# A change to a kernel

A Trainium2 kernel in raw Bass. Each change is traced through the code before it is run; then its result is given, and at the end why.

## The inputs

From the reference program:

~~~python
D_MODEL = 1024
BATCH = 1
SEQ = 256
DEPTH = 2
CHUNK = 64
Q_BLOCK = 128
HEAD_DIM = 64
RMS_EPS = 1e-6
A_HEADS = 4
A_V_DIM = 2 * HEAD_DIM
B_HEADS = 8
IDX_HEADS = 4
IDX_DIM = HEAD_DIM
TOPK_MAX = 256
C_HEADS = D_MODEL // HEAD_DIM
C_LEFT_CHUNKS = 8
C_BAND = (C_LEFT_CHUNKS + 1) * CHUNK
C_REL_CLIP = 128
T5_BUCKETS = 32
T5_MAX_DIST = 1024
T5_HEADS = A_HEADS + B_HEADS
N_GROUPS = 4
EXPERTS_PER_GROUP = 8
N_EXPERTS = N_GROUPS * EXPERTS_PER_GROUP
EXPERT_TOPK = 2
D_EXPERT = D_MODEL // 2
N_EVEN = (DEPTH + 1) // 2
N_ODD = DEPTH // 2
AB_WIDTHS = (A_HEADS * 2 * HEAD_DIM, A_HEADS * 2 * HEAD_DIM, A_HEADS * A_V_DIM,
             B_HEADS * HEAD_DIM, HEAD_DIM, HEAD_DIM, IDX_HEADS * IDX_DIM, IDX_DIM, IDX_HEADS)
AB_SPLITS = tuple(sum(AB_WIDTHS[:i + 1]) for i in range(len(AB_WIDTHS) - 1))
AB_IN = sum(AB_WIDTHS)
AB_OUT = A_HEADS * A_V_DIM + B_HEADS * HEAD_DIM
NEG = -1e30
kernel_name = "hybrid_chunk_causal_diff_dsa_band_hmoe"
def setup_inputs(seed: int = 0) -> dict:
    key = jax.random.key(seed)
    ks = jax.random.split(key, 20)
    f32 = jnp.float32
    def nrm(k, shape, fan_in):
        return jax.random.normal(k, shape, f32) * (fan_in ** -0.5)
    def gain(k, shape):
        return 1.0 + 0.02 * jax.random.normal(k, shape, f32)
    return {
        "x": jax.random.normal(ks[0], (BATCH, SEQ, D_MODEL), f32),
        "t5_bias": 0.2 * jax.random.normal(ks[1], (T5_BUCKETS, T5_HEADS), f32),
        "ln_mix": gain(ks[2], (DEPTH, D_MODEL)),
        "ln_ffn": gain(ks[3], (DEPTH, D_MODEL)),
        "ln_final": gain(ks[4], (D_MODEL,)),
        "ab_w_in": nrm(ks[5], (N_EVEN, D_MODEL, AB_IN), D_MODEL),
        "ab_w_out": nrm(ks[6], (N_EVEN, AB_OUT, D_MODEL), AB_OUT),
        "diff_lambda": 0.1 * jax.random.normal(ks[7], (N_EVEN, 4, HEAD_DIM), f32),
        "diff_subln": gain(ks[8], (N_EVEN, A_V_DIM)),
        "c_w_in": nrm(ks[9], (N_ODD, D_MODEL, 3 * C_HEADS * HEAD_DIM), D_MODEL),
        "c_w_out": nrm(ks[10], (N_ODD, C_HEADS * HEAD_DIM, D_MODEL), C_HEADS * HEAD_DIM),
        "c_rel_bias": 0.2 * jax.random.normal(ks[11], (N_ODD, 2 * C_REL_CLIP + 1, C_HEADS), f32),
        "moe_w_rg": nrm(ks[12], (DEPTH, D_MODEL, N_GROUPS), D_MODEL),
        "moe_b_rg": 0.01 * jax.random.normal(ks[13], (DEPTH, N_GROUPS), f32),
        "moe_w_re": nrm(ks[14], (DEPTH, D_MODEL, N_EXPERTS), D_MODEL),
        "moe_b_re": 0.01 * jax.random.normal(ks[15], (DEPTH, N_EXPERTS), f32),
        "moe_w_gate": nrm(ks[16], (DEPTH, N_EXPERTS, D_MODEL, D_EXPERT), D_MODEL),
        "moe_w_up": nrm(ks[17], (DEPTH, N_EXPERTS, D_MODEL, D_EXPERT), D_MODEL),
        "moe_w_down": nrm(ks[18], (DEPTH, N_EXPERTS, D_EXPERT, D_MODEL), D_EXPERT),
    }
def setup_inputs(seed=0):
    import zlib
    import numpy as np
    out = dict(_drawn_inputs(seed))
    spreads = {}
    factors = {'ln_final': 2.867, 'moe_b_rg': 7.136, 'moe_b_re': 2.922}
    for name, (base, spread) in spreads.items():
        noise = np.random.default_rng([zlib.crc32(name.encode()), seed]).standard_normal(out[name].shape)
        drawn = base * np.exp(spread * noise) if base else spread * noise
        out[name] = __import__('jax').numpy.asarray(drawn.astype(out[name].dtype))
    for name, factor in factors.items():
        out[name] = (out[name] * factor).astype(out[name].dtype)
    return out
~~~

## The kernel

This version passes the check below. Parts that the changes do not touch are left out, as marked.

~~~python
from contextlib import ExitStack
import numpy as np
import concourse.bass as bass
from concourse import mybir
FP32 = mybir.dt.float32
INT32 = mybir.dt.int32
ALU = mybir.AluOpType
ACT = mybir.ActivationFunctionType
AX = mybir.AxisListType
P = 128
SEQ, D, DEPTH = 256, 1024, 2
NT = SEQ // P
NK = D // P
CHUNK = 64
EPS = 1e-6
A_HEADS, B_HEADS, C_HEADS, IDX_HEADS, HD = 4, 8, 16, 4, 64
A_V = 2 * HD
TOPK = SEQ // 4
SCALE = HD ** -0.5
BUCKETS = 32
NEG = -1e30
GONE = -3e38
LAM_INIT = 0.8 - 0.6 * 1.0
GROUPS, PER_GROUP, TOP_EXPERTS = 4, 8, 2
EXPERTS = GROUPS * PER_GROUP
F = D // 2
NF = F // P
ROUTES = GROUPS + EXPERTS
CW = 256
AB_IN = 2500
A_CHUNKS = -(-AB_IN // CW)
C_CHUNKS = 3 * D // CW
IN_CHUNKS = (A_CHUNKS, C_CHUNKS)
IN_WIDTH = (AB_IN, 3 * D)
SLOT_W = NK * CW
OUT_CHUNKS = D * NK // SLOT_W
KPC = NK // OUT_CHUNKS
AT_ONCE = 2
SLOTS = P // AT_ONCE
PAIRS = EXPERTS // AT_ONCE
MAX_PASSES = SEQ // SLOTS
PEELED = 2
LAST = 3
PICKED = SEQ * TOP_EXPERTS
UP_CHUNKS = 4
KPU = NK // UP_CHUNKS
CHUNKS = 2 * UP_CHUNKS + NF
BL = SEQ + P - 1
BW = BL + 1
PICKS = NT * AT_ONCE
UNITS = 16
ATT = 3
FLUSH = 4
PLACES = CHUNKS + OUT_CHUNKS
IN_BIAS = C_HEADS * SEQ // SLOT_W
SPARE = 2
ONCE = 1 + IN_BIAS + 1 + SPARE
ROUND = PLACES // (PLACES - CHUNKS)
def once(i, c):
    return c - OUT_CHUNKS if i == 1 and 0 <= c - OUT_CHUNKS < ONCE else None
def place_of(i, c):
    return (i * CHUNKS + c - (ONCE if (i, c) >= (1, OUT_CHUNKS) else 0)) % PLACES
def signal_of(i, c):
    p = place_of(i, c)
    return p if i < 2 else p - p % 2
def loads(layer, i, c):
    p = signal_of(i, c)
    mixer = p < IN_CHUNKS[layer] or p >= CHUNKS
    return mixer + sum(once(*n) is None and signal_of(*n) == p and (n[0] < 2 or place_of(*n) == p) for n in
                       [divmod(m, CHUNKS) for m in range(i * CHUNKS + c + 1)])
def left_at(p):
    return ROUND * CHUNKS - 1 - max(m for m in range(ROUND * CHUNKS) if once(*divmod(m, CHUNKS)) is None
                                    and place_of(*divmod(m, CHUNKS)) == p)
def used_before(i, c):
    p = place_of(i, c)
    return 1 + max(m for m in range(i * CHUNKS + c) if once(*divmod(m, CHUNKS)) is None and place_of(*divmod(m, CHUNKS)) == p)
def unit_of(layer, u):
    g, qt, j = u // 4, u // 2 % 2, u % 2
    kind = "c" if layer else ("b", "b", "a", "a")[g]
    return kind, 2 * (g if layer else g % 2) + j, qt, P * (qt + 1)
ORDER = ([8, 9, 6, 7, 0, 2, 4, 1, 3, 5], [8, 0, 4, 1, 5, 9, 2, 6, 10, 3, 7, 11])
BY_DVE = ([8, 9, 1, 3], [4, 1, 9, 6, 3, 11])
STEP_AFTER = ([(0, 3), (2, 1), (2, 3), (4, 0), (4, 1), (4, 3), (1, 0), (1, 1), (1, 3), (3, 0), (3, 1), (3, 3),
               (5, 0), (5, 1), (5, 3)],
              [(1, 1), (1, 3), (5, 1), (5, 3), (2, 1), (2, 3), (6, 1), (6, 3), (3, 0), (3, 2), (7, 0), (7, 3),
               (11, 0), (11, 1), (11, 3)])
SPREAD_AFTER = (6, 0)
INDEX_AFTER = {(6, 1): 0, (6, 2): 1, (6, 3): 2, (7, 0): 3}
def events(layer):
    out, step = [], 0
    for pos, c in enumerate(ORDER[layer]):
        for quarter in range(4):
            out.append(("tile", pos, quarter))
            if quarter == 3:
                out.append(("copy", pos, None))
            if layer == 0:
                if (c, quarter) == SPREAD_AFTER:
                    out.append(("spread", None, None))
                if (c, quarter) in INDEX_AFTER:
                    out.append(("index", INDEX_AFTER[c, quarter], None))
            if (c, quarter) in STEP_AFTER[layer]:
                out.append(("step", step, None))
                step += 1
    return out + [("step", n, None) for n in range(step, UNITS + FLUSH)]
OUT_ORDER = ([4, 5, 6, 7, 0, 1, 2, 3], [0, 1, 2, 3, 4, 5, 6, 7])
EARLY = 4
OUT_BANK = (6, 7, 4, 5)
GATHER_BANK = ((0, 1, 2, 3), (6, 7, 4, 5))
PER_BANK = 2
AREA = SLOTS * (AT_ONCE + 1)
COPIES = AT_ONCE * NT
FIRST_COPIES = NK // PER_BANK * COPIES
Y_BANK = (0, 1, 4, 5)
def output_due(n):
    return n >= FLUSH and (n - FLUSH) % 2 == 1
def by_dve(layer, pos):
    return ORDER[layer][pos] in BY_DVE[layer]
def copies(layer, pos):
    return sum(by_dve(layer, n) == by_dve(layer, pos) for n in range(pos + 1))
def build(nc, x, x_turned, gain0, t5, ln_mix, ln_ffn, ln_final, ab_in, ab_out, lam, subln, c_in, c_out, rel,
          w_rg, b_rg, w_re, b_re, w_gate, w_up, w_down, consts, hot_t5, hot_rel, out):
    ctx = ExitStack()
    with ctx:
        def sb(name, shape, dt=FP32):
            return ctx.enter_context(nc.sbuf_tensor(name, shape, dt))
        def sem(name):
            return ctx.enter_context(nc.semaphore(name))
        def per_layer(name):
            return [sem(f"{name}{l}") for l in range(DEPTH)]
        places = sb("places", [P, PLACES, SLOT_W])
        spare_places = sb("spare_places", [P, SPARE, SLOT_W])
        h = sb("h", [P, NT, D])
# ... lines 133 to 135 left out
        gain_att = sb("gain_att", [P, D + ATT * 2 * SEQ])
# ... lines 137 to 142 left out
        PS = ctx.enter_context(nc.psum_tensor("PS", [P, 8, 512], FP32))
        bounce = nc.dram_tensor("bounce", [DEPTH, C_HEADS, BW], FP32, kind="Internal")
        wo = places[:, CHUNKS:PLACES, :].rearrange("p c (k n) -> p c k n", n=D)
        xn = acts[:, 0:NT * D].rearrange("p (t n) -> p t n", t=NT)
        xT = acts[:, NT * D:2 * NT * D].rearrange("p (k n) -> p k n", k=NK)
# ... lines 148 to 153 left out
        before = kon[:, 2 * P:3 * P]
        ones = kon[:, 3 * P:4 * P]
        def at(base, *shape):
            n = int(np.prod(shape))
            ap = mix[:, base:base + n]
            if len(shape) == 2:
                ap = ap.rearrange("p (a b) -> p a b", b=shape[1])
            if len(shape) == 3:
                ap = ap.rearrange("p (a b c) -> p a b c", b=shape[1], c=shape[2])
            return ap
# ... lines 164 to 220 left out
        def place(p):
            return places[:, p, :]
        def whole(i, c):
            n = once(i, c)
            if n is None:
                return place(place_of(i, c))
            if n <= IN_BIAS:
                return raw[:, (n - 1) * SLOT_W:n * SLOT_W]
            if n == IN_BIAS + 1:
                return gain_att[:, 0:SLOT_W]
            return spare_places[:, n - IN_BIAS - 2, :]
        def slot(i, c, e):
            w = SLOT_W // AT_ONCE
            return at((5120, 1536)[e], w) if once(i, c) == 0 else whole(i, c)[:, e * w:(e + 1) * w]
        s_x, s_kon, s_half = [sem(f"x_in{t}") for t in range(NT)], sem("consts_in"), sem("half_set")
        s_tab, s_lamin = sem("tables_in"), sem("lambda_in")
# ... lines 237 to 241 left out
        s_gain, s_ss, s_ms, s_rs, s_xn = sem("gain_in"), sem("squares"), sem("mean_sq"), sem("rstd"), sem("normed")
        s_turn, s_td, s_ta = sem("turned"), sem("turned_dve"), sem("turned_act")
        s_place = [[sem(f"loaded{l}_{p}") for p in range(PLACES)] for l in range(DEPTH)]
        s_once = [sem(f"once_{n}") for n in range(ONCE)]
        s_proj, s_pa, s_pd = per_layer("projected"), per_layer("proj_act"), per_layer("proj_dve")
        s_is, s_ir, s_drop = sem("index_scores"), sem("index_relu"), sem("selection")
# ... lines 248 to 256 left out
        s_go = per_layer("routed")
        s_used = per_layer("chunks_used")
        s_now, s_pk, s_pw = per_layer("columns_copied"), sem("picked"), per_layer("pick_weighted")
        s_wt, s_base = sem("weights_known"), sem("bases_known")
# ... lines 261 to 268 left out
        def raw_rows(l, heads):
            return bass.AP(bounce, l * C_HEADS * BW, [[1, P], [BW, heads], [1, SEQ]])
        block = ctx.enter_context(nc.Block())
        def proj_dst(l, c):
            if l == 0:
                return [qkA[:, 0:2], qkA[:, 2:4], qkA[:, 4:6], qkA[:, 6:8], vA[:, :, 0:CW], vA[:, :, CW:2 * CW],
                        qB[:, 0:2], qB[:, 2:4], kqi[:, 0:2], kqi[:, 2:4]][c]
            return qkC[:, 2 * c:2 * c + 2] if c < 8 else vC[:, :, (c - 8) * CW:(c - 7) * CW]
        @block.sync
        def _(sp):
            def first_loads():
                rows = place(0).rearrange("p (k n) -> p k n", n=CW)
                for half in range(2):
                    ks = slice(half * NK // 2, (half + 1) * NK // 2)
                    sp.dma_start(x_raw[:, ks], x_turned[:, ks]).then_inc(s_xt[half], 16)
                    sp.dma_start(rows[:, ks], in_v[0][ORDER[0][0], :, ks]).then_inc(s_half0 if half else s_place[0][0], 16)
                for t in range(NT):
                    sp.dma_start(h[:, t, :], x[0, t * P:(t + 1) * P, :]).then_inc(s_x[t], 16)
                w_in(0, 1)
                sp.dma_start(kon[:, :], consts).then_inc(s_kon, 16)
                w_in(0, 2)
                w_in(0, 3)
            def w_in(l, pos):
                c = ORDER[l][pos]
                n = min(CW, IN_WIDTH[l] - c * CW)
                dst = place(pos).rearrange("p (k n) -> p k n", n=CW)[:, :, 0:n]
                sp.dma_start(dst, in_v[l][c, :, :, 0:n]).then_inc(s_place[l][pos], 16)
            def first_small():
                sp.dma_start(lamb, lam[0:1].broadcast_to((P, 4, HD))).then_inc(s_lamin, 16)
                sp.dma_start(sublnb, subln[0:1].broadcast_to((P, A_V))).then_inc(s_lamin, 16)
            def router_in(l):
                if l == 0:
                    for k in range(DEPTH):
                        sp.dma_start(br[:, k, 0:GROUPS], b_rg[k:k + 1].broadcast_to((P, GROUPS))).then_inc(s_br, 16)
                        sp.dma_start(br[:, k, GROUPS:ROUTES], b_re[k:k + 1].broadcast_to((P, EXPERTS))).then_inc(s_br, 16)
                sp.dma_start(wr[:, :, 0:GROUPS], w_rg[l].rearrange("(k p) g -> p k g", k=NK)).then_inc(s_wr[l], 16)
                sp.dma_start(wr[:, :, GROUPS:ROUTES], w_re[l].rearrange("(k p) g -> p k g", k=NK)).then_inc(s_wr[l], 16)
            def w_out(l, c):
                sp.dma_start(wo[:, c], out_v[l][c]).then_inc(s_place[l][CHUNKS + c], 16)
            def block_of(c):
                if c < 2 * UP_CHUNKS:
                    return (w_gate, c) if c < UP_CHUNKS else (w_up, c - UP_CHUNKS)
                return w_down, c - 2 * UP_CHUNKS
            def chunk(l, pair, i, c):
                n = once(i, c)
                signal = s_place[l][place_of(i, c)] if n is None else s_once[n]
                src, j = block_of(c)
                if n == 0:
                    w = SLOT_W // AT_ONCE
                    for e in range(AT_ONCE):
                        sp.dma_start(slot(i, c, e), src[l, pair, j // 2, :, j % 2, e * w:(e + 1) * w]).then_inc(signal, 16)
                    return
                sp.dma_start(whole(i, c), src[l, bass.ds(pair, 1), j // 2, :, j % 2].rearrange("o p n -> p (o n)")).then_inc(signal, 16)
            def two_chunks(l, pair, i, c):
                src, j = block_of(c)
                p = place_of(i, c)
                dst = places[:, p:p + 2, :].rearrange("p c n -> p (c n)")
                sp.dma_start(dst, src[l, bass.ds(pair, 1), j // 2].rearrange("o p c n -> p (o c n)")).then_inc(s_place[l][p], 16)
            for l in range(DEPTH):
                if l == 0:
                    first_loads()
                    first_small()
                    sp.wait_ge(s_vecsb, 2)
                    sp.dma_start(bounce.ap()[0, 0:A_HEADS + B_HEADS], rows_t5).then_inc(s_vecout, 16)
                    sp.dma_start(bounce.ap()[1], rows_rel).then_inc(s_vecout, 16)
                    sp.wait_ge(s_vecout, 32)
                    sp.dma_start(bias[:, 0:A_HEADS + B_HEADS, :], raw_rows(0, A_HEADS + B_HEADS)).then_inc(s_z[0], 16)
                for c in range(0 if l else 4, IN_CHUNKS[l]):
                    if l:
                        sp.wait_ge(s_used[0], trips * CHUNKS - left_at(c))
                    w_in(l, c)
                if l:
                    sp.dma_start(bias[:, :, :], raw_rows(1, C_HEADS)).then_inc(s_z[1], 16)
                router_in(l)
                for c in range(OUT_CHUNKS):
                    if l:
                        sp.wait_ge(s_used[0], trips * CHUNKS - left_at(CHUNKS + c))
                    w_out(l, c)
                for c in range(CHUNKS):
                    if c < IN_CHUNKS[l]:
                        sp.wait_ge(s_proj[l], c + 1)
                    chunk(l, 0, 0, c)
                for c in range(OUT_CHUNKS + ONCE - SPARE, OUT_CHUNKS + ONCE):
                    chunk(l, 1, 1, c)
                sp.wait_ge(s_lo, UNITS * l + UNITS)
                if l == 0:
                    sp.wait_ge(s_ssa, 3 * 4)
                for c in range(OUT_CHUNKS + 1, OUT_CHUNKS + 1 + IN_BIAS):
                    chunk(l, 1, 1, c)
                for m in range(OUT_CHUNKS):
                    sp.wait_ge(s_od[l], 3 + m + 1)
                    chunk(l, 1, 1, m)
                sp.wait_ge(s_xn, 5 * l + 3)
                chunk(l, 1, 1, OUT_CHUNKS + 1 + IN_BIAS)
                sp.wait_ge(s_ss, 2 * (2 * l + 1) + 2)
                chunk(l, 1, 1, OUT_CHUNKS)
                for c in range(OUT_CHUNKS + ONCE, CHUNKS):
                    sp.wait_ge(s_used[l], used_before(1, c))
                    chunk(l, 1, 1, c)
                for i in range(2, ROUND):
                    for c in range(0, CHUNKS, 2):
                        sp.wait_ge(s_used[l], used_before(i, c + 1))
                        two_chunks(l, i, i, c)
                sp.wait_ge(s_go[l], 1)
                trips = sp.snap(sp.value_load(more_passes[0:1, 0:1], min_val=0, max_val=MAX_PASSES - 1) * PAIRS + PAIRS)
                with sp.Fori(0, trips // ROUND - 1) as g:
                    for i in range(ROUND, 2 * ROUND):
                        for c in range(0, CHUNKS, 2):
                            sp.wait_ge(s_used[l], g * (ROUND * CHUNKS) + used_before(i, c + 1))
                            two_chunks(l, (g * ROUND + i) % PAIRS, i, c)
            for q in range(2 * NT):
                t, cols = q // 2, slice(q % 2 * D // 2, (q % 2 + 1) * D // 2)
                sp.wait_ge(s_xn, DEPTH * 5 - 2 + q + 1)
                sp.dma_start(out[0, t * P:(t + 1) * P, cols], xn[:, t, cols]).then_inc(s_final, 16)
            sp.wait_ge(s_final, 16 * 2 * NT)
        @block.gpsimd
        def _(pool):
            pool.memset(half, -0.5).then_inc(s_half, 1)
            def rstd_of(n, t):
                pool.wait_ge(s_ss, 2 * n + t + 1)
                pool.tensor_scalar(rstd[:, t:t + 1], ss[:, t:t + 1], 1.0 / D, EPS, ALU.mult, ALU.add).then_inc(s_ms, 1)
                pool.wait_ge(s_ms, 2 * n + t + 1)
                pool.tensor_tensor(rstd[:, t:t + 1], rstd[:, t:t + 1], half[:, 0:1], ALU.pow).then_inc(s_rs, 1)
            def carry_waits(site):
                pool.tensor_tensor(spare[:, site:site + 1], half[:, 0:1], half[:, 0:1], ALU.mult)
            pool.wait_ge(s_half, 1)
            for t in range(NT):
                rstd_of(0, t)
            for l in range(DEPTH):
                if l == 0:
                    for n in range(4):
                        cols = slice(2 * n, 2 * n + 2)
                        pool.wait_ge(s_ssa, 3 * n + 3)
                        pool.tensor_scalar(rsa[:, cols], ssa[:, cols], 1.0 / A_V, EPS, ALU.mult, ALU.add).then_inc(s_msa, 1)
                        pool.wait_ge(s_msa, n + 1)
                        pool.tensor_tensor(rsa[:, cols], rsa[:, cols], half[:, 0:2], ALU.pow).then_inc(s_rsa, 1)
                        pool.wait_ge(s_rsa, 2 * n + 1)
                        ya = xn[:, n % 2, CW * (n // 2):CW * (n // 2 + 1)].rearrange("p (a n) -> p a n", n=A_V)
                        pool.tensor_tensor(ya, ya, rsa[:, cols].unsqueeze(2).broadcast_to((P, 2, A_V)), ALU.mult).then_inc(s_rsa, 1)
                        pool.wait_ge(s_rsa, 2 * n + 2)
# ... lines 409 to 411 left out
                def pick_rows(i, first=False):
                    experts = bass.ds(i % PAIRS * AT_ONCE, AT_ONCE)
                    if not first:
                        pool.wait_ge(s_pw[l], i * PICKS)
                    pool.tensor_copy(now, rank[:, :, experts]).then_inc(s_now[l], 1)
                    pool.tensor_copy(now_w, comb[:, :, experts]).then_inc(s_now[l], 1)
                    pool.tensor_copy(now_slots, kon[:, bass.ds(i // PAIRS * SLOTS + 4 * P, SLOTS)]).then_inc(s_now[l], 1)
                    pool.wait_ge(s_now[l], i * 3 + 3)
# ... lines 420 to 436 left out
                more = pool.value_load(more_passes[0:1, 0:1], min_val=0, max_val=MAX_PASSES - 1)
                with pool.Fori(0, pool.snap(more * PAIRS + (PAIRS - PEELED - 1))) as i:
                    pick_rows(i + (PEELED + 1))
                if l + 1 < DEPTH:
                    for t in range(NT):
# ... lines 442 to 445 left out
        def _(act):
            gains = [ln_mix[0:1], ln_ffn[0:1], ln_mix[1:2], ln_ffn[1:2], ln_final.rearrange("(a d) -> a d", a=1)]
            def load_gain(n):
                if n > 1:
                    act.wait_ge(s_xn, 5 * (n // 2) + 2 * (n % 2) - 2)
                act.dma_start(gain, gains[n].broadcast_to((P, D))).then_inc(s_gain, 16)
            def squares(n, t, junk):
                act.activation(junk, h[:, t], ACT.Square, accum_out=ss[:, t:t + 1]).then_inc(s_ss, 1)
            def turn_copy(j, t):
                act.wait_ge(s_turn, 4 * j + 2 * t + 2)
                act.activation(xT[:, 4:8, t * P:(t + 1) * P], PS[:, 2 * t + 1].rearrange("p (k n) -> p k n", k=4), ACT.Copy)\
                    .then_inc(s_ta, 1)
            def exps(l, u):
                act.wait_ge(s_lo, UNITS * l + u + 1)
                n = unit_of(l, u)[3]
                for j in range(2):
                    act.activation(att[:, u % ATT, j, 0:n], att[:, u % ATT, j, 0:n], ACT.Exp, bias=nmax[:, u % ATT, j:j + 1],
                                   accum_out=den[:, 2 * u + j:2 * u + j + 1]).then_inc(s_ex, 1)
            def probs_copy(l, u):
                kind, _, _, n = unit_of(l, u)
                w = n if kind == "a" else 2 * n
                act.wait_ge(s_tp, UNITS * l + u + 1)
                if u >= 2:
                    act.wait_ge(s_pv, UNITS * l + u - 1)
                act.activation(pT[:, u % 2, 0:w], PS[:, 2 + u % 2, 0:w], ACT.Copy).then_inc(s_pt, 1)
            def outputs(l, u):
                kind, i, qt, _ = unit_of(l, u)
                act.wait_ge(s_pv, UNITS * l + u + 1)
                act.activation((qB if kind == "b" else qkC)[:, i, qt * P:(qt + 1) * P], PS[:, 4 + u % 2, 0:P], ACT.Copy)\
                    .then_inc(s_out[l], 1)
            def outputs_a(u):
                g, qt = u // 4, u // 2 % 2
                n = 2 * (g - 2) + qt
                act.wait_ge(s_pv, u + 1)
                for j in range(2):
                    act.activation(sqa[:, n, j * A_V:(j + 1) * A_V], PS[:, 4 + qt, j * A_V:(j + 1) * A_V], ACT.Square,
                                   accum_out=ssa[:, 2 * n + j:2 * n + j + 1]).then_inc(s_ssa, 1)
                act.activation(xn[:, qt, CW * (g - 2):CW * (g - 1)], PS[:, 4 + qt, 0:CW], ACT.Copy).then_inc(s_ssa, 1)
            def spread_copy():
                act.wait_ge(s_spread, 1)
                act.activation(vB, PS[:, 5, 0:NT * HD].rearrange("p (t n) -> p t n", t=NT), ACT.Copy).then_inc(s_vb, 1)
                act.activation(wI, PS[:, 5, NT * HD:NT * (HD + IDX_HEADS)].rearrange("p (t n) -> p t n", t=NT), ACT.Copy,
                               scale=(IDX_HEADS ** -0.5) * (HD ** -0.5)).then_inc(s_vb, 1)
            def index_relu(v):
                n = P * (v // 2 + 1)
                act.wait_ge(s_is, v + 1)
                if v == 0:
                    act.wait_ge(s_vecout, 32)
                if v >= 2:
                    act.wait_ge(s_drop, 2 * (v - 1))
                act.activation(att[:, v % 2, :, 0:n], PS[:, 0:2, 0:n], ACT.Relu).then_inc(s_ir, 1)
            def mixer(l):
                for what, n, _ in events(l):
                    if what == "copy" and not by_dve(l, n):
                        act.wait_ge(s_proj[l], n + 1)
                        act.activation(proj_dst(l, ORDER[l][n]), PS[:, 6 + n % 2].rearrange("p (a n) -> p a n", a=2), ACT.Copy)\
# ... lines 502 to 506 left out
                    elif what == "step":
                        if n == 0 and l:
                            act.wait_ge(s_xn, 5 * l)
                        if 2 <= n <= UNITS + 1:
                            probs_copy(l, n - 2)
                        if n < UNITS:
                            exps(l, n)
                        if output_due(n) and unit_of(l, n - FLUSH)[0] == "a":
                            outputs_a(n - FLUSH)
                        if n >= FLUSH and unit_of(l, n - FLUSH)[0] != "a":
                            outputs(l, n - FLUSH)
            act.dma_start(gain_col, gain0).then_inc(s_gcol, 16)
# ... lines 519 to 535 left out
            for l in range(DEPTH):
# ... lines 537 to 547 left out
                def counts_copy(t):
                    act.wait_ge(s_rk, 2 * NT * l + 2 * t + 2)
                    act.activation(known[:, t], PS[:, 5, t * P:t * P + 2 * EXPERTS + 1], ACT.Copy).then_inc(s_known, 1)
                def exps_of(t):
                    for j, (a, b) in enumerate(((rd_g, re_g), (rd_e, re_e))):
                        act.wait_ge(s_rd, 2 * NT * l + 2 * t + j + 1)
                        act.activation(b[:, t], a[:, t], ACT.Exp).then_inc(s_re, 1)
# ... lines 555 to 564 left out
                def gathered_copy(b):
                    act.wait_ge(s_g, NK * l + b + 1)
                    act.activation(sorted_x[0][:, b * 512:(b + 1) * 512], PS[:, GATHER_BANK[0][b]], ACT.Copy).then_inc(s_xa, 1)
                def entry_of(i, e, j):
                    return act.value_load(tables[0:1, j, bass.ds(i * AT_ONCE + e, 1)], min_val=0, max_val=(SEQ, SLOTS, SEQ)[j])
                def entries_of(i, e):
                    return [entry_of(i, e, j) for j in range(3)]
                def ranges(entries, ready, blocks=slice(0, NK), first_of_all=False):
                    for e in range(AT_ONCE):
                        first, to, second = entries[e]
                        for t, start, at_col in ((0, first, e * SLOTS), (1, second, to + e * SLOTS)):
                            src = acts[:, bass.ds(start + (NT * D if t == 0 else 0), NK * SEQ)].rearrange("p (b n) -> p b n", b=NK)
                            dst = mix[:, bass.ds(at_col, NK * AREA)].rearrange("p (b n) -> p b n", b=NK)
                            if not (first_of_all and e == t == 0):
                                act.wait_ge(s_xg[l], ready + 2 * e + t)
                            act.activation(dst[:, blocks, 0:SLOTS], src[:, blocks, 0:SLOTS], ACT.Copy).then_inc(s_xg[l], 1)
                def experts(i, first=False, final=False):
                    if not final:
                        entries = [entries_of(i + 1, e) for e in range(AT_ONCE)]
                    act.wait_ge(s_used[l], i * CHUNKS + UP_CHUNKS)
                    if not first:
                        act.wait_ge(s_ht[l], i)
                    act.activation(hid, PS[:, 2], ACT.Silu).then_inc(s_si[l], 1)
                    if not final:
                        act.wait_ge(s_used[l], i * CHUNKS + 2 * UP_CHUNKS)
                        ranges(entries, i * COPIES + FIRST_COPIES)
                    act.wait_ge(s_ht[l], i + 1)
                    act.activation(hidT, PS[:, 2].rearrange("p (k n) -> p k n", k=NF), ACT.Copy).then_inc(s_hT[l], 1)
                    act.wait_ge(s_used[l], i * CHUNKS + CHUNKS)
                    act.activation(ye[:, 0:512], PS[:, 6], ACT.Copy).then_inc(s_ya[l], 1)
                for b in range(NK // PER_BANK):
                    gathered_copy(b)
                counts_copy(1)
                act.wait_ge(s_base, 3 * l + 2)
                early = [[0 if (j, e) == (0, 0) else entry_of(0, e, j) for j in range(2)] for e in range(AT_ONCE)]
                act.wait_ge(s_base, 3 * l + 3)
                entries = [early[0] + [0], early[1] + [entry_of(0, 1, 2)]]
                exps_of(1)
                for b in range(NK // PER_BANK):
                    act.wait_ge(s_xd, NK // PER_BANK * l + b + 1)
                    if b == 0:
                        act.wait_ge(s_xa, NK // PER_BANK * (l + 1))
                    ranges(entries, b * COPIES, slice(b * PER_BANK, (b + 1) * PER_BANK), b == 0)
                act.wait_ge(s_go[l], 1)
                experts(0, first=True)
                experts(1)
                act.wait_ge(s_used[l], CHUNKS + OUT_CHUNKS + ONCE)
                load_gain(2 * l + 2)
                act.wait_ge(s_go[l], 1)
                more = act.value_load(more_passes[0:1, 0:1], min_val=0, max_val=MAX_PASSES - 1)
                trips = act.snap(more * PAIRS + PAIRS)
                with act.Fori(0, trips - (PEELED + LAST)) as i:
                    experts(i + PEELED)
                for n in range(LAST, 0, -1):
                    experts(trips - n, final=(n == 1))
                for t in range(NT):
                    act.wait_ge(s_add[l], 2 * (t + 1))
                    squares(2 * l + 2, t, xn[:, t])
        @block.vector
        def _(dve):
            chain = [0]
            def link(ins):
                chain[0] += 1
                ins.then_inc(s_dve, 1)
                dve.wait_ge(s_dve, chain[0])
            def scaled(n, t, cols=slice(0, D)):
                dve.wait_ge(s_rs, 2 * n + t + 1)
                dve.wait_ge(s_gain, 16 * n)
                dve.scalar_tensor_tensor(xn[:, t, cols], h[:, t, cols], rstd[:, t:t + 1], gain[:, cols], ALU.mult, ALU.mult)\
                    .then_inc(s_xn, 1)
            def norm(n):
                for t in range(NT):
                    scaled(n, t)
            def turn_copy(j, t):
                dve.wait_ge(s_turn, 4 * j + 2 * t + 1)
                dve.tensor_copy(xT[:, 0:4, t * P:(t + 1) * P], PS[:, 2 * t].rearrange("p (k n) -> p k n", k=4)).then_inc(s_td, 1)
            def mask_bias(l, heads):
                dve.wait_ge(s_z[l], 16)
                link(dve.memset(bias[0:CHUNK, 0:heads, 0:CHUNK], NEG))
            def first_of(k, scores, top, out_sel, w):
                link(dve.tensor_scalar(over[:, 0:w], scores, top, 0.0, ALU.is_gt, ALU.add, accum_out=left[:, 0:1]))
                link(dve.tensor_scalar(same[:, 0:w], scores, top, None, ALU.is_equal))
                link(dve.tensor_scalar(left[:, 1:2], left[:, 0:1], -1.0, float(k), ALU.mult, ALU.add))
                link(dve.tensor_tensor_scan(cand[:, 0:w], same[:, 0:w], same[:, 0:w], 0.0, ALU.add, ALU.max))
                link(dve.scalar_tensor_tensor(same[:, 0:w], cand[:, 0:w], left[:, 1:2], same[:, 0:w], ALU.is_le, ALU.mult))
                link(dve.tensor_tensor(out_sel, same[:, 0:w], over[:, 0:w], ALU.add))
            def select(qt):
# ... lines 652 to 667 left out
                for r in range(TOPK // 8):
                    link(dve.max(top8, cand[:, 0:n]))
                    if r + 1 < TOPK // 8:
                        link(dve.match_replace(cand[:, 0:n], top8, cand[:, 0:n], GONE))
                first_of(TOPK, isc[:, 0:n], top8[:, 7:8], same[:, 0:n], n)
                link(dve.tensor_scalar(drop[qt][:, 0:n], same[:, 0:n], -1.0, -NEG, ALU.add, ALU.mult))
            def logits(l, u):
# ... lines 675 to 686 left out
                if kind == "b":
                    link(dve.tensor_tensor(a, a, drop[qt][:, 0:n].unsqueeze(1).broadcast_to((P, 2, n)), ALU.add))
                dve.tensor_reduce(nmax[:, u % ATT, :], a, AX.X, ALU.max, negate=True).then_inc(s_lo, 1)
            def combine(l, u):
                kind, _, _, n = unit_of(l, u)
# ... lines 692 to 702 left out
            def mixer(l):
                for what, n, _ in events(l):
                    if what == "copy" and by_dve(l, n):
                        dve.wait_ge(s_proj[l], n + 1)
                        src = PS[:, 6 + n % 2].rearrange("p (a n) -> p a n", a=2)
                        if l == 0 and n == 0:
                            dve.wait_ge(s_rbs, 1)
                            dve.tensor_tensor(kqi[:, 0:2], src, rstd_rows.unsqueeze(1).broadcast_to((P, 2, SEQ)), ALU.mult)\
                                .then_inc(s_pd[0], 1)
                            scale_x()
                        elif l == 0 and n == 1:
                            m = AB_IN % P
                            dve.tensor_tensor(kqi[:, 2], src[:, 0], rstd_rows, ALU.mult)
# ... lines 716 to 719 left out
                    elif what == "spread":
                        dve.wait_ge(s_spread, 2)
                        dve.tensor_copy(kqi[HD:P, 0:4:3], PS[HD:P, 4].rearrange("p (a n) -> p a n", a=2)).then_inc(s_twice, 1)
                    elif what == "index" and n % 2 == 1:
                        select(n // 2)
                    elif what == "step":
# ... lines 726 to 731 left out
            def residual(l, q):
                t, n = q // 2, q % 2
                dve.wait_ge(s_od[l], q + 1 if q < 3 else 3 + OUT_CHUNKS)
                dve.tensor_tensor(h[:, t, 512 * n:512 * n + 512], PS[:, OUT_BANK[q]], h[:, t, 512 * n:512 * n + 512], ALU.add)\
                    .then_inc(s_h, 1)
            def gained(l, t, b):
                dve.wait_ge(s_h, 4 * l + 2 * t + b + 1)
                if t == 0 and b == 0:
                    dve.wait_ge(s_gain, 16 * (2 * l + 1))
                cols = slice(512 * b, 512 * b + 512)
                ins = dve.tensor_tensor(xn[:, t, cols], h[:, t, cols], gain[:, cols], ALU.mult)
                if b or t:
                    ins.then_inc(s_xn, 1)
            def rescaled(l, t):
                dve.wait_ge(s_turn, 4 * (2 * l + 1) + 2 * t + 2)
                dve.wait_ge(s_rs, 2 * (2 * l + 1) + t + 1)
                dve.tensor_scalar(xn[:, t], xn[:, t], rstd[:, t:t + 1], None, ALU.mult)
# ... lines 749 to 756 left out
            def ge(a):
                return a.rearrange("p (g e) -> p g e", g=GROUPS)
            def by_expert(t):
                return group[:, t].unsqueeze(2).broadcast_to((P, GROUPS, PER_GROUP))
            def route(l, t):
                def col(a):
                    return a[:, t:t + 1]
# ... lines 764 to 766 left out
                link(dve.scalar_tensor_tensor(lg[:, t], PS[:, 6 + t, P:P + ROUTES], rstd[:, t:t + 1], br[:, l], ALU.mult, ALU.add))
                link(dve.tensor_reduce(col(gm), lg[:, t, 0:GROUPS], AX.X, ALU.max))
                dve.tensor_scalar(rd_g[:, t], lg[:, t, 0:GROUPS], col(gm), None, ALU.subtract).then_inc(s_rd, 1)
                link(dve.tensor_scalar(group[:, t], lg[:, t, 0:GROUPS], col(gm), None, ALU.is_equal))
# ... lines 771 to 784 left out
                dve.tensor_tensor_scan(chose_before[:, t, EXPERTS + 1:2 * EXPERTS + 1], chose[:, t], chose[:, t], 0.0,
                                       ALU.add, ALU.max).then_inc(s_ch, 1)
            def weights(l, t, known=None):
                def col(a):
                    return a[:, t:t + 1]
# ... lines 790 to 803 left out
            def picks(l, t):
                dve.wait_ge(s_rk, 2 * NT * l + 2 * t + 1)
                link(dve.scalar_tensor_tensor(prod[:, t], PS[:, 4, t * P:t * P + EXPERTS], 1.0, chose[:, t], ALU.add, ALU.mult,
                                              accum_out=both[:, t:t + 1]))
                link(dve.tensor_reduce(late[:, t:t + 1], prod[:, t], AX.X, ALU.max))
                link(dve.tensor_tensor(early[:, t:t + 1], both[:, t:t + 1], late[:, t:t + 1], ALU.subtract))
                iota = kon[:, 4 * P:4 * P + SEQ]
                link(dve.tensor_scalar(pick[:, t], iota, late[:, t:t + 1], None, ALU.is_equal))
                dve.scalar_tensor_tensor(pick[:, t], iota, early[:, t:t + 1], pick[:, t], ALU.is_equal, ALU.add).then_inc(s_pk, 1)
            def later_entries():
                for j in range(1, MAX_PASSES):
                    cols = slice(j * EXPERTS, (j + 1) * EXPERTS)
                    part = prod[0:1, 1]
                    dve.tensor_scalar(tables[0:1, 0, cols], known[0:1, 0, EXPERTS:2 * EXPERTS], float(SLOTS * j), float(SEQ),
                                      ALU.add, ALU.min)
                    link(dve.tensor_scalar(part, known[0:1, 0, 0:EXPERTS], -float(SLOTS * j), 0.0, ALU.add, ALU.max))
                    link(dve.tensor_scalar(tables[0:1, 1, cols], part, float(SLOTS), None, ALU.min))
                    link(dve.tensor_scalar(part, known[0:1, 0, 0:EXPERTS], -1.0, float(SLOTS * j), ALU.mult, ALU.add))
                    link(dve.scalar_tensor_tensor(part, part, 0.0, known[0:1, 1, EXPERTS:2 * EXPERTS], ALU.max, ALU.add))
                    link(dve.tensor_scalar(tables[0:1, 2, cols], part, float(SEQ), None, ALU.min))
# ... lines 824 to 841 left out
            def gathered_copy(l, b):
                dve.wait_ge(s_g, NK * l + NK // PER_BANK + b + 1)
                dve.tensor_copy(sorted_x[1][:, b * 512:(b + 1) * 512], PS[:, GATHER_BANK[1][b]]).then_inc(s_xd, 1)
# ... lines 845 to 852 left out
            def scale_x():
                dve.wait_ge(s_xua, NK // 2)
                for half in range(2):
                    ks = slice(half * NK // 2, (half + 1) * NK // 2)
                    dve.tensor_tensor(xT[:, ks], x_gained[:, ks], rstd_rows.unsqueeze(1).broadcast_to((P, NK // 2, SEQ)), ALU.mult)\
                        .then_inc(s_xs, 1)
                dve.wait_ge(s_vec, 1)
                dve.tensor_copy(rows_t5, PS[0:A_HEADS + B_HEADS, 4, 0:BW]).then_inc(s_vecsb, 1)
            def lambdas():
                dve.wait_ge(s_lamin, 32)
                for j in range(2):
                    link(dve.tensor_tensor(lamb[:, 2 * j], lamb[:, 2 * j], lamb[:, 2 * j + 1], ALU.mult))
                    dve.tensor_reduce(lsum[:, j:j + 1], lamb[:, 2 * j], AX.X, ALU.add).then_inc(s_lred, 1)
                dve.wait_ge(s_lexp, 1)
                link(dve.tensor_tensor(nlam, lsum[:, 3:4], lsum[:, 2:3], ALU.subtract))
                link(dve.tensor_scalar(nlam, nlam, -LAM_INIT, None, ALU.add))
                link(dve.tensor_scalar(sublnb, sublnb, 1.0 - LAM_INIT, None, ALU.mult))
            for l in range(DEPTH):
# ... lines 871 to 899 left out
                ranks(l)
                def experts(i):
                    dve.wait_ge(s_used[l], i * CHUNKS + 2 * UP_CHUNKS)
                    dve.wait_ge(s_si[l], i + 1)
                    dve.tensor_tensor(hid, PS[:, 3], hid, ALU.mult).then_inc(s_hi[l], 1)
                    dve.wait_ge(s_pkt[l], i + 1)
                    dve.tensor_copy(pickT, PS[:, 3, 0:NT * P].rearrange("p (t n) -> p t n", t=NT)).then_inc(s_pkT[l], 1)
                    dve.wait_ge(s_used[l], i * CHUNKS + CHUNKS)
                    dve.tensor_copy(ye[:, 512:1024], PS[:, 7]).then_inc(s_yd[l], 1)
                experts(0)
# ... lines 910 to 926 left out
        def _(pe):
            mm = nc.tensor.matmul
            turns = [0]
            def half_turn(t, b):
                for kk in range(4):
                    last = nc.tensor.transpose(PS[:, 2 * t + b, kk * P:(kk + 1) * P], xn[:, t, (4 * b + kk) * P:(4 * b + kk + 1) * P], ident)
                last.then_inc(s_turn, 1)
            def turn(t):
                for b in range(2):
                    half_turn(t, b)
                turns[0] += 1
            def turned(t=1):
                pe.wait_ge(s_td, turns[0] + t - 1)
                pe.wait_ge(s_ta, turns[0] + t - 1)
            def copied(l, c):
                pos = ORDER[l].index(c)
                pe.wait_ge((s_pd if by_dve(l, pos) else s_pa)[l], copies(l, pos))
# ... lines 944 to 971 left out
            def pair_scores(q, kt, qt, n, signal):
                for j in range(2):
                    last = mm(PS[:, j, 0:n], q[HD * j:HD * j + HD, qt * P:(qt + 1) * P],
                              kt[HD * j:HD * j + HD, 0:n], start=True, stop=True)
                last.then_inc(signal, 1)
            def rstd_along():
                pe.wait_ge(s_kon, 16)
                for t in range(NT):
                    pe.wait_ge(s_dg, t + 1)
                    last = mm(PS[:, 0, t * P:(t + 1) * P], ones, rstd_diag[:, t], start=True, stop=True)
                last.then_inc(s_rb, 1)
            def bias_rows():
                pe.wait_ge(s_tab, 16 * 4)
                mm(PS[0:A_HEADS + B_HEADS, 4, 0:BW], tab5, hot5, start=True, stop=True).then_inc(s_vec, 1)
                for a in range(2):
                    last = mm(PS[0:C_HEADS, 5, 0:BW], tabr[:, a], hotr[:, a], start=(a == 0), stop=(a == 1))
                last.then_inc(s_vec, 1)
            def spread():
                copied(0, 8)
                copied(0, 9)
                pe.wait_ge(s_vecsb, 2)
                for t in range(NT):
                    for n, o, src in ((HD, t * HD, kqi[HD:P, 0]), (IDX_HEADS, NT * HD + t * IDX_HEADS, kqi[HD:HD + IDX_HEADS, 3])):
                        last = nc.tensor.transpose(PS[:, 5, o:o + n], src[:, t * P:(t + 1) * P], ident[HD:HD + n, HD:HD + n])
                last.then_inc(s_spread, 1)
                for j in range(2):
                    last = mm(PS[HD:P, 4, j * SEQ:(j + 1) * SEQ], ident[0:HD, 0:HD], kqi[0:HD, 3 * j], start=True, stop=True)
                last.then_inc(s_spread, 1)
            def index_scores(v):
                if v:
                    pe.wait_ge(s_ir, v)
                else:
                    pe.wait_ge(s_twice, 1)
                pair_scores(kqi[:, 1 + v % 2], kqi[:, 3], v // 2, P * (v // 2 + 1), s_is)
# ... lines 1006 to 1023 left out
            def turn_probs(l, u):
                kind, _, qt, n = unit_of(l, u)
                pe.wait_ge(s_co, UNITS * l + u + 1)
                if u >= 2:
                    pe.wait_ge(s_pt, UNITS * l + u - 1)
                for j in range(1 if kind == "a" else 2):
                    for kt in range(n // P):
                        o = (j * (n // P) + kt) * P
                        last = nc.tensor.transpose(PS[:, 2 + u % 2, o:o + P], att[:, u % ATT, j, kt * P:(kt + 1) * P], ident)
                last.then_inc(s_tp, 1)
# ... lines 1034 to 1061 left out
            def out_part(l, q, part, signal=False):
                t, b = q // 2, q % 2
                for m in part:
                    k = m if q == 3 else OUT_ORDER[l][m]
                    if q == 0:
                        pe.wait_ge(s_place[l][CHUNKS + k // KPC], 16)
                    if l:
                        src = qkC[:, k]
# ... lines 1070 to 1077 left out
            def early_out(l, n):
                q, part = n // 2, range(n % 2 * EARLY // 2, (n % 2 + 1) * EARLY // 2)
                if n == 0:
                    pe.wait_ge(s_out[l], 8)
                if part[0] == 0:
                    copied(l, ORDER[l][q - 2])
                out_part(l, q, part)
            def turn_heads(t):
                for b in range(2):
                    for kk in range(2):
                        k = 2 * b + kk
                        last = nc.tensor.transpose(PS[:, 2 * t + b, kk * P:(kk + 1) * P], xn[:, t, k * P:(k + 1) * P], ident)
                    last.then_inc(s_turn, 1)
                turns[0] += 1
# ... lines 1092 to 1114 left out
            def route(l, t, ks=range(NK)):
                if t == 0:
                    pe.wait_ge(s_wr[l], 32)
                for k in ks:
                    if k == 0:
                        pe.wait_ge(s_td, turns[0])
                    if k == NK // 2:
                        pe.wait_ge(s_ta, turns[0])
                    last = mm(PS[0:ROUTES, 6 + t, 0:P], wr[:, k, :], xT[:, k, t * P:(t + 1) * P], start=(k == 0), stop=(k == NK - 1))
                if NK - 1 in ks:
                    last.then_inc(s_lT, 1)
            def route_back(l, t):
                pe.wait_ge(s_lc, NT * l + t + 1)
                nc.tensor.transpose(PS[:, 6 + t, P:P + ROUTES], logT[0:ROUTES, t], ident[0:ROUTES, 0:ROUTES]).then_inc(s_lg, 1)
            def ranks(l, t):
                pe.wait_ge(s_ch, NT * l + t + 1)
                o = t * P
                mm(PS[:, 4, o:o + EXPERTS], before, chose_before[:, t, 0:EXPERTS], start=True, stop=False)
                mm(PS[:, 4, o:o + EXPERTS], ones, chose_before[:, t, EXPERTS:2 * EXPERTS], start=False, stop=True).then_inc(s_rk, 1)
                mm(PS[:, 5, o:o + 2 * EXPERTS + 1], ones, chose_before[:, t], start=True, stop=True).then_inc(s_rk, 1)
            def gather(l, t):
                pe.wait_ge(s_pk, NT * l + t + 1)
                for b, bank in enumerate(GATHER_BANK[t]):
                    if bank == 5:
                        pe.wait_ge(s_known, NT * (l + 1))
                    for kk in range(PER_BANK):
                        k = b * PER_BANK + kk
                        last = mm(PS[:, bank, kk * SEQ:(kk + 1) * SEQ], xn[:, t, k * P:(k + 1) * P], pick[:, t], start=True, stop=True)
                    last.then_inc(s_g, 1)
            def experts(l):
                def chunk_there(n, c, rounds):
                    if once(n, c) is not None:
                        pe.wait_ge(s_once[once(n, c)], (AT_ONCE if once(n, c) == 0 else 1) * 16 * (l + 1))
                    else:
                        pe.wait_ge(s_place[l][signal_of(n, c)], rounds * (16 * (ROUND * CHUNKS // PLACES)) + 16 * loads(l, n, c))
                def up_chunk(i, first, n, rounds, c):
                    part = c // UP_CHUNKS
# ... lines 1152 to 1161 left out
                    for kk in range(KPU):
                        k = c % UP_CHUNKS * KPU + kk
                        for e in range(AT_ONCE):
                            last = mm(PS[e * SLOTS:(e + 1) * SLOTS, 2 + part, :], xg[:, k, e * SLOTS:(e + 1) * SLOTS],
                                      w[e][:, kk, :], start=(k == 0), stop=(k == NK - 1))
                    last.then_inc(s_used[l], 1)
                def down_chunk(n, rounds, k):
                    chunk_there(n, 2 * UP_CHUNKS + k, rounds)
                    w = [slot(n, 2 * UP_CHUNKS + k, e) for e in range(AT_ONCE)]
                    for b in range(2):
                        for e in range(AT_ONCE):
                            last = mm(PS[e * SLOTS:(e + 1) * SLOTS, 6 + b, :], hidT[:, k, e * SLOTS:(e + 1) * SLOTS],
                                      w[e][:, 512 * b:512 * b + 512], start=(k == 0), stop=(k == NF - 1))
                    last.then_inc(s_used[l], 1)
                def scatter(q, first=False, final=False):
                    t, b = q // 2, q % 2
                    last = mm(PS[:, Y_BANK[q]], pickT[:, t], ye[:, 512 * b:512 * b + 512], start=first, stop=final)
                    if final:
                        last.then_inc(s_sca[l], 1)
                def ye_there(i):
                    pe.wait_ge(s_ya[l], i + 1)
                    pe.wait_ge(s_yd[l], i + 1)
                    pe.wait_ge(s_pkT[l], i + 1)
# ... lines 1185 to 1264 left out
_INS = ["x", "x_turned", "gain_column", "t5_bias", "ln_mix", "ln_ffn", "ln_final", "ab_w_in", "ab_w_out", "diff_lambda", "diff_subln", "c_w_in",
# ... lines 1266 to 1286 left out
    def mixer_in(w):
        chunks = -(-w.shape[1] // CW)
        padded = np.zeros((D, chunks * CW), w.dtype)
        padded[:, :w.shape[1]] = w
        return padded.reshape(NK, P, chunks, CW).transpose(2, 1, 0, 3)
    def mixer_out(w):
        return w.reshape(OUT_CHUNKS, KPC, P, D).transpose(0, 2, 1, 3)
    def up(w):
        return w.reshape(DEPTH, PAIRS, AT_ONCE, UP_CHUNKS // 2, 2, KPU, P, F).transpose(0, 1, 3, 6, 4, 2, 5, 7) \
            .reshape(DEPTH, PAIRS, UP_CHUNKS // 2, P, 2, SLOT_W)
    def down(w):
        return w.reshape(DEPTH, PAIRS, AT_ONCE, NF // 2, 2, P, D).transpose(0, 1, 3, 5, 4, 2, 6).reshape(DEPTH, PAIRS, NF // 2, P, 2, SLOT_W)
# ... lines 1299 to 1302 left out
def kernel(**inputs):
# ... lines 1304 to 1309 left out
    for name in _INS + ["consts", "hot_t5", "hot_rel"]:
# ... lines 1311 to 1313 left out
        args.append(nc.dram_tensor(f"in_{name}", a.shape, mybir.dt.from_np(a.dtype), kind="ExternalInput").ap())
    args.append(nc.dram_tensor("out_0", (1, SEQ, D), FP32, kind="ExternalOutput").ap())
# ... lines 1316 to 1319 left out
~~~

## The check

Each version is built for the chip and then run in the instruction-level simulator with its race detector on. The run must end, and the outputs must be finite and agree with the reference within bounds. A version can fail by a data race, a semaphore race, a deadlock, NaN or inf, wrong values, a read of memory that it has not written, or a refusal by the build. The simulator fills memory that was never written with NaN and refuses most reads of bytes that still belong to an earlier tile.

## Change 1, to the kernel above

~~~diff
--- before.py
+++ after.py
@@ -56,10 +56,11 @@
 SPARE = 2
 ONCE = 1 + IN_BIAS + 1 + SPARE
 ROUND = PLACES // (PLACES - CHUNKS)
+KEPT = ROUND - 1
 def once(i, c):
-    return c - OUT_CHUNKS if i == 1 and 0 <= c - OUT_CHUNKS < ONCE else None
+    return c - OUT_CHUNKS if i == KEPT and 0 <= c - OUT_CHUNKS < ONCE else None
 def place_of(i, c):
-    return (i * CHUNKS + c - (ONCE if (i, c) >= (1, OUT_CHUNKS) else 0)) % PLACES
+    return (i * CHUNKS + c - (ONCE if (i, c) >= (KEPT, OUT_CHUNKS) else 0)) % PLACES
 def signal_of(i, c):
     p = place_of(i, c)
     return p if i < 2 else p - p % 2
@@ -69,8 +70,7 @@
     return mixer + sum(once(*n) is None and signal_of(*n) == p and (n[0] < 2 or place_of(*n) == p) for n in
                        [divmod(m, CHUNKS) for m in range(i * CHUNKS + c + 1)])
 def left_at(p):
-    return ROUND * CHUNKS - 1 - max(m for m in range(ROUND * CHUNKS) if once(*divmod(m, CHUNKS)) is None
-                                    and place_of(*divmod(m, CHUNKS)) == p)
+    return 2 * ROUND * CHUNKS - 1 - max(m for m in range(2 * ROUND * CHUNKS) if place_of(*divmod(m, CHUNKS)) == p)
 def used_before(i, c):
     p = place_of(i, c)
     return 1 + max(m for m in range(i * CHUNKS + c) if once(*divmod(m, CHUNKS)) is None and place_of(*divmod(m, CHUNKS)) == p)
@@ -349,26 +349,27 @@
                         sp.wait_ge(s_proj[l], c + 1)
                     chunk(l, 0, 0, c)
                 for c in range(OUT_CHUNKS + ONCE - SPARE, OUT_CHUNKS + ONCE):
-                    chunk(l, 1, 1, c)
+                    chunk(l, KEPT, KEPT, c)
                 sp.wait_ge(s_lo, UNITS * l + UNITS)
                 if l == 0:
                     sp.wait_ge(s_ssa, 3 * 4)
                 for c in range(OUT_CHUNKS + 1, OUT_CHUNKS + 1 + IN_BIAS):
-                    chunk(l, 1, 1, c)
+                    chunk(l, KEPT, KEPT, c)
                 for m in range(OUT_CHUNKS):
                     sp.wait_ge(s_od[l], 3 + m + 1)
                     chunk(l, 1, 1, m)
                 sp.wait_ge(s_xn, 5 * l + 3)
-                chunk(l, 1, 1, OUT_CHUNKS + 1 + IN_BIAS)
+                chunk(l, KEPT, KEPT, OUT_CHUNKS + 1 + IN_BIAS)
                 sp.wait_ge(s_ss, 2 * (2 * l + 1) + 2)
-                chunk(l, 1, 1, OUT_CHUNKS)
-                for c in range(OUT_CHUNKS + ONCE, CHUNKS):
+                chunk(l, KEPT, KEPT, OUT_CHUNKS)
+                for c in range(OUT_CHUNKS, CHUNKS):
                     sp.wait_ge(s_used[l], used_before(1, c))
                     chunk(l, 1, 1, c)
                 for i in range(2, ROUND):
                     for c in range(0, CHUNKS, 2):
-                        sp.wait_ge(s_used[l], used_before(i, c + 1))
-                        two_chunks(l, i, i, c)
+                        if once(i, c) is None:
+                            sp.wait_ge(s_used[l], used_before(i, c + 1))
+                            two_chunks(l, i, i, c)
                 sp.wait_ge(s_go[l], 1)
                 trips = sp.snap(sp.value_load(more_passes[0:1, 0:1], min_val=0, max_val=MAX_PASSES - 1) * PAIRS + PAIRS)
                 with sp.Fori(0, trips // ROUND - 1) as g:
~~~

### Trace

1. Hunks in order.
 - Constants: adds `KEPT = ROUND - 1`. With SLOT_W = 8*256 = 2048, OUT_CHUNKS = 4, CHUNKS = 12, PLACES = 16, IN_BIAS = 2, ONCE = 6 and ROUND = 4, KEPT is 3. `once` and `place_of` switch from pair 1 to pair 3.
 - `left_at`: the maximum now runs over 96 chunk numbers, with no `once` filter.
 - Sync queue: the six chunks loaded once (two halves in `mix`, two in `raw`, one in `gain_att`, two in `spare_places`) now hold pair 3, chunks 4 to 9. They signal `s_once`.
 - Sync queue: pair 1 loads chunks 4 to 11 into the ring singly. The loop over pairs 2 and 3 skips the once chunks.

2. Does the ring still map cleanly?
 - Pair 0 takes places 0..11.
 - Pair 1 takes 12..15, then 0..7.
 - Pair 2 takes 8..15, then 0..3.
 - Pair 3 takes 4..7 for c = 0..3. Its c = 10, 11 give (36+10-6)%16 = 8 and 9.
 - Pair 4 starts at 42%16 = 10, pair 5 at 6, pair 6 at 2, pair 7 at 14, and pair 8 at 10 again.
 Every even c from pair 2 on lands on an even place of at most 14, so `places[:, p:p + 2, :]` stays in bounds.

3. Do the skips match? In pair 3 the step of two visits c = 0, 2, 4, 6, 8, 10. `once(3, c)` is not None for 4, 6, 8, and it covers exactly 4..9, so no pair is half skipped. Pair 3, c = 10 waits for `used_before(3, 11)`. Place 9 was last held by pair 2, c = 1 (m = 25), so the wait is 26, and place 8's last use is m = 24. Both places are protected.

4. Pair 1, c = 4..11: `used_before(1, 4)` looks up place 0, held by m = 0, giving 1; c = 11 looks up place 7, giving 8. These loads are single and signal their own place, as `signal_of` says for i < 2. For pair 3, c = 10 in layer 0, `loads` is mixer 1 + (0,8) + (2,0) + (3,10) = 4, which is what `s_place[0][8]` receives. Place 9's single loads stay on its own semaphore, and its later ones ride on place 8. The counts hold.

5. `left_at`: chunk numbers 80..95 cover all 16 places consecutively under the shifted mapping, and the mapping repeats every 48. So left_at is 95 minus a number in 80..95, that is 0..15. trips is a multiple of 16, hence whole rounds of four pairs. `trips * CHUNKS - left_at(c)` is one past the last chunk in that place. The missing filter matters only for m in 40..45, which are below the maximum. This hunk is consistent.

6. `s_once` values: once 0 is loaded as two DMAs and the wait is `AT_ONCE * 16 * (l + 1)`; the others add 16 per layer. The spare pair is loaded early in both layers. In layer 1 this follows sync waits on `s_used[0]` near the end of the trips, past pair 3. No stale spare is overwritten.

7. The extra buffers now stay occupied until pair 3's chunks are consumed, two pairs longer. Who else writes them in that interval? Start with `gain_att`.
 - Once 3 is `return gain_att[:, 0:SLOT_W]`, columns 0..2047, read as pair 3, chunk 4 + 3 = 7.
 - That chunk's matmuls raise `s_used[l]` to 3*12 + 8 = 44.
 - The buffer is [P, D + ATT*2*SEQ] = 1024 + 1536 = 2560 columns. It holds `gain` (1024 columns) and `att` (1536).
 - The lines that slice it are left out. If `gain` is 0..1023 it lies wholly inside the chunk. If it were 1536..2559 it would still overlap 512 columns. Either order of the two parts overlaps.

8. The writer of `gain` on the Activation queue:
 - after `experts(0, first=True)` and `experts(1)` come `act.wait_ge(s_used[l], CHUNKS + OUT_CHUNKS + ONCE)` and `load_gain(2 * l + 2)`.
 - The wait value is 12 + 4 + 6 = 22. In the earlier version that counted pair 1's chunks 0..9, the last of the once chunks, so it released `gain_att` exactly.
 - The diff does not alter this line. `experts(1)` itself waits for s_used = 24 before its last copy, so the DMA goes out around 24.
 - The wait inside `load_gain(2)` is `s_xn >= 5*1 - 2 = 3`, met long before, since the sync queue waits for the same 3 before loading this chunk.

9. Is there any other line that holds the gain DMA back until 44, or the chunk back until after it? The chunk load is `sp.wait_ge(s_xn, 5 * l + 3)` then `chunk(l, KEPT, KEPT, OUT_CHUNKS + 1 + IN_BIAS)`. It is issued before the sync queue's wait on `s_go`. The PE's printed guard for chunk 7 of pair 3 is `pe.wait_ge(s_once[once(n, c)], ...)`, met by the chunk's own load.
 Nothing printed makes the gain DMA wait for that matmul. The PE does depend on later Activation work, such as `s_hT` of pair 2, issued after the DMA. That orders only the issue: the Trainium skill says of DMA engines that only the full completion semaphore shows the data landed, and `s_gain` is waited for on the Vector queue in `scaled` and `gained`. So the DMA write and the PE read of the same columns are unordered.

10. Even if the DMA lands first in practice, pair 3's expert weights in up to 1024 columns become ln gains, so the values would be wrong too. In layer 0 `load_gain(2)` runs, in layer 1 `load_gain(4)`; both hit the chunk. The simulator's detector should meet the unordered pair before outputs are compared.

11. Remaining buffers, briefly. In `mix`, the once halves start at 1536 and 5120. `ranges` writes up to 128 + 7*192 + 64 = 1536, exclusive, so the later pairs' gathered columns stop just short of the first half. What else lives near 5120 is left out. `raw` is next rewritten for layer 1 after `s_used[0]` waits near the end of the trips. `spare_places` has no other printed writer.

12. Weighing: ring, counts and skips close. The open fault is the stale release value 22 on the Activation queue against the needed 44, met on every schedule in layer 0. The forecast is a data race between the gain DMA and the PE's reads of pair 3's chunk 7 in `gain_att`; wrong values would be the consequence behind it.

Verdict before the run: it fails with a data race (chance of passing: 4 in 100).

### Result

The version failed with a data race.

~~~text
RaceCondition: Single-core race (core 0)
READ(gain_att) without proper synchronization with prior op WRITE(gain_att) that updates gain_in to 32, but this READ only waited on gain_in >= 16. The prior op is SDMA packets on HWDGE queue of Activation (qActDynamicHW) engines 0,1,2,3,4,5,6,7,8,9,10,11,12,13,14,15 (#6 on engine 0).
Prior Instruction I-1536 : ACT DMACopy wait:S[normed]>=3 out=[dt.float32@gain_att_set:[[2560, 128], [1, 1024]]] in=[dt.float32@in_ln_mix_set+1024:[[0, 128], [1, 1024]]] queue=qActDynamicHW mode=Copy oob_is_err=True cce_op=AluOpType.bypass single_packet=False ant_dge_precooked=True  update:S[gain_in]+=16
Current Instruction I-5119 :  PE Matmult wait:S[once_3]>=16 out=[dt.float32@PS_set+1536:[[4096, 64], [1, 512]]] in=[dt.float32@gain_att_set:[[2560, 128], [1, 512]], dt.float32@mix_set+1152:[[6144, 128], [1, 64]]] start_tensor_calc=False stop_tensor_calc=False tile_size=(128, 64) tile_position=(0, 0) 
~~~

## Trying a fix

Steps 8 and 9 found this fault: the Activation DMA raises gain_in to 32 while the PE's once_3 matmul reads columns 0 to 511. Its release must exceed 44 without holding back `experts(2)`, so it moves behind the `Fori`. The same stale-distance slip sits in the sync `Fori`: `used_before(4, 1)` gives 28, but later rounds need 34.

~~~diff
--- before.py
+++ after.py
@@ -376,5 +376,5 @@
                     for i in range(ROUND, 2 * ROUND):
                         for c in range(0, CHUNKS, 2):
-                            sp.wait_ge(s_used[l], g * (ROUND * CHUNKS) + used_before(i, c + 1))
+                            sp.wait_ge(s_used[l], g * (ROUND * CHUNKS) + (i * CHUNKS + c + 2 - PLACES))
                             two_chunks(l, (g * ROUND + i) % PAIRS, i, c)
             for q in range(2 * NT):
@@ -610,6 +610,4 @@
                 experts(0, first=True)
                 experts(1)
-                act.wait_ge(s_used[l], CHUNKS + OUT_CHUNKS + ONCE)
-                load_gain(2 * l + 2)
                 act.wait_ge(s_go[l], 1)
                 more = act.value_load(more_passes[0:1, 0:1], min_val=0, max_val=MAX_PASSES - 1)
@@ -617,4 +615,6 @@
                 with act.Fori(0, trips - (PEELED + LAST)) as i:
                     experts(i + PEELED)
+                act.wait_ge(s_used[l], KEPT * CHUNKS + OUT_CHUNKS + ONCE)
+                load_gain(2 * l + 2)
                 for n in range(LAST, 0, -1):
                     experts(trips - n, final=(n == 1))
~~~

With at least 16 trips, the Activation loop has finished pair 12 or later before the gain DMA, so 46 is met without a cycle. In the sync loop a chunk's place was last held 16 numbers earlier in every later round; in the first round the new wait is only stricter, and chunks up to 47 are already issued. The risk is in left-out lines: other users of `mix` or `raw`, and the PE's round counts. Chance of passing: 82 in 100.

The patched version passed the check.

The run confirms that the patched version, not run on a chip, has no race left on `gain_att`. The patch cures both faults, though no run tested the ring hunk alone. "Its release must exceed 44" is false: 44 suffices. The gain load gives up its overlap with pairs 4 to `trips - 4`; peeling `experts` through pair 3 would keep it. In the first round 28 is enough for pair 4's chunks 0 and 1, and 34 orders more than it must.

## Why change 1 failed

The rule, from the message and code: a buffer may be rewritten only when the rewrite is ordered after its last read, here by a wait on `s_used` that counts that read. Before the change, 22 covered pair 1's chunk 7, used at 20. In the ring, a wait taken from the first round holds later only if the distance to the previous holder has not become shorter. Before the change it was 16 in every round; after it, the first round's 22 becomes 16. On a chip this is harm: the Trainium skill calls unsynchronised access to the same memory a real hazard, and gains would replace expert weights.

The trace in hindsight. The forecast was right. Steps 7 to 9 decided it. The message confirms step 7's conditional placement: the DMA starts at column 0 of `gain_att`. Step 8's "exactly" is loose: in the earlier version the chunk in `gain_att`, pair 1's chunk 7, was used at 20, two before the 22.

Step 12 is false in "ring, counts and skips close". The trips of the `Fori` with g ≥ 1 were never computed. At g = 1, pair 8's chunks 0 and 1 wait for 48 + 28 = 76, and the queue's preceding load had waited for 80, but pair 6's chunks 8 and 9 free places 10 and 11 only at 82. The skip falls between a place's previous holder and pair 4, or pair 5's chunks 0 and 1, so `used_before` there is 6 short from the next round on. No run shows this fault: the first stopped at the gain DMA, and the patched version had both hunks.

Step 11 rests on left-out definitions for `raw` and `mix`; the pass of the patched version shows no fault there, though it names no layout.

To carry over. When a chunk borrowed from another buffer moves to a later pair, recompute every wait that releases that buffer, on other queues too. Also recompute one later trip of any loop whose waits are extrapolated from the first round.
